# A change to a kernel

A Trainium2 kernel in raw Bass. Each change is traced through the code before it is run; then its result is given, and at the end why.

## The inputs

From the reference program:

~~~python
D_MODEL = 1024
BATCH = 1
SEQ = 512
DEPTH = 1
DA_HEADS = 4
DA_HEAD_DIM = 64
DA_V_DIM = 2 * DA_HEAD_DIM
DA_QK_WIDTH = DA_HEADS * 2 * DA_HEAD_DIM
DA_WIDTH = DA_HEADS * DA_V_DIM
Q_BLOCK = 128
HB_HEADS = 4
HB_HEAD_DIM = 64
HB_WIDTH = HB_HEADS * HB_HEAD_DIM
MAX_NEG_LOGIT = 80.0
GC_HEADS = 4
GC_KEY_DIM = 32
GC_VAL_DIM = 64
GC_KEY_WIDTH = GC_HEADS * GC_KEY_DIM
GC_WIDTH = GC_HEADS * GC_VAL_DIM
GC_GATE_RANK = 16
GC_GATE_NORMALIZER = 16.0
CHUNK = 64
N_BRANCH = 3
D_FF = 4 * D_MODEL
N_MOD = 6
EPS = 1e-6
IN_SIZES = (DA_QK_WIDTH, DA_QK_WIDTH, DA_WIDTH,
            HB_WIDTH, HB_WIDTH, HB_WIDTH, HB_WIDTH, HB_WIDTH,
            GC_KEY_WIDTH, GC_KEY_WIDTH, GC_WIDTH, GC_WIDTH,
            GC_GATE_RANK, GC_GATE_RANK,
            N_BRANCH * D_MODEL)
D_IN = (2 * DA_QK_WIDTH + DA_WIDTH + 5 * HB_WIDTH + 2 * GC_KEY_WIDTH + 2 * GC_WIDTH
        + 2 * GC_GATE_RANK + N_BRANCH * D_MODEL)
DEPTH_2 = 2
N_MIXERS = 2
N_ATTN_LAYERS = (DEPTH_2 + 1) // 2
def setup_inputs(seed=0):
    out = dict(first_inputs(seed))
    for name, value in second_inputs(seed + 1).items():
        if name != "x":
            out[name + "_2"] = value
    return out
def setup_inputs(seed=0):
    import zlib
    import numpy as np
    out = dict(_drawn_inputs(seed))
    spreads = {}
    factors = {'diff_lambda': 2.667,
     'diff_subln_g': 3.711,
     'hgrn_norm_g': 6.04,
     'gla_gate_b': 8.0,
     'gla_norm_g': 7.155,
     'sgu_ln_g_2': 3.682,
     'sgu_ln_b_2': 21.902,
     'ffn_conv_b_2': 3.491,
     'sgu_b_s_2': 4.88}
    for name, (base, spread) in spreads.items():
        noise = np.random.default_rng([zlib.crc32(name.encode()), seed]).standard_normal(out[name].shape)
        drawn = base * np.exp(spread * noise) if base else spread * noise
        out[name] = __import__('jax').numpy.asarray(drawn.astype(out[name].dtype))
    for name, factor in factors.items():
        out[name] = (out[name] * factor).astype(out[name].dtype)
    return out
~~~

## The kernel

This version passes the check below. Parts that the changes do not touch are left out, as marked.

~~~python
import concourse.bass as bass
from concourse import mybir
F32 = mybir.dt.float32
F32R = mybir.dt.float32r
U8 = mybir.dt.uint8
ALU = mybir.AluOpType
ACT = mybir.ActivationFunctionType
AX = mybir.AxisListType.X
ADD, SUB, MUL, MAX, MIN = ALU.add, ALU.subtract, ALU.mult, ALU.max, ALU.min
T = 512
EPS = 1e-6
LAM_INIT = 0.2
KB = 1024
# ... lines 14 to 17 left out
        u.append((tag, [(w, k, n) for k, n in parts], c))
# ... lines 19 to 76 left out
            cols("sgu_w_in_2", "su", full, [(128 * (4 * p + 2 * i), 256)])
        for j in range(4):
            cols("sgu_w_out_2", "dn", [(4 * p, 4)], [(256 * j, 256)])
    ffn(1)
    return u
def unit_size(u):
    return sum(n for _, _, n in u[1]), sum(w for _, w in u[2])
# ... lines 84 to 90 stand in the diff
for _n, _w in VEC:
    VOFF[_n] = (_o, _w)
    _o += _w
NV = _o
# ... lines 95 to 101 stand in the diff
    sems = {e: nc.alloc_semaphore(f"s_{e.lower()}") for e in lists}
    dcount = {}
    def flat(w):
        for t in w:
            if t is None:
                continue
            if isinstance(t, list):
                yield from flat(t)
            else:
                yield t
    def op(e, fn, *waits, inc=True):
        if inc:
            count[e] += 1
        lists[e].append((list(flat(waits)), fn, (sems[e], 1) if inc else None))
        return (e, count[e]) if inc else None
    def dma(e, name, dst, src, *waits):
        if name not in sems:
            sems[name] = nc.alloc_semaphore(f"d_{name}")
            dcount[name] = 0
        dcount[name] += 16
        lists[e].append((list(flat(waits)), lambda g: g.dma_start(dst, src), (sems[name], 16)))
        return (name, dcount[name])
    def pe(fn, *w, inc=True):
        return op("PE", fn, *w, inc=inc)
    def act(o, i, f, *w, **k):
        return op("ACT", lambda g: g.activation(o, i, f, **k), *w)
    def tt(o, a, b, f, *w, e="DVE"):
        return op(e, lambda g: g.tensor_tensor(o, a, b, f), *w)
    def ts(o, a, s1, s2, f1, f2, *w, e="DVE"):
        return op(e, lambda g: (g.tensor_scalar(o, a, s1, s2, f1, f2) if f2 else g.tensor_scalar(o, a, s1, None, f1)), *w)
    def stt(o, a, s, b, f1, f2, *w):
        return op("DVE", lambda g: g.scalar_tensor_tensor(out=o, in0=a, scalar=s, in1=b, op0=f1, op1=f2), *w)
    def cp(o, a, *w, e="DVE"):
        if e == "ACT":
            return act(o, a, ACT.Copy, *w)
        return op(e, lambda g: g.tensor_copy(o, a), *w)
    def recip(o, a, *w):
        return op("DVE", lambda g: g.reciprocal(o, a), *w)
    def mm(o, l, r, st, sp, *w, inc=False):
        return pe(lambda g: g.matmul(o, l, r, start=st, stop=sp), *w, inc=inc)
    base = 16640
    lim = 229344
    def at(name, off, shape, dt=F32):
        n = 4
        for s in shape:
            n *= s
        assert base + off + n <= lim, (name, base + off + n)
        return nc.alloc_sbuf_tensor_at(name, [128] + list(shape), dt, offset=base + off)
    V = at("V", 0, [NV])
# ... lines 151 to 154 left out
    CC = at("CC", o, [8]); o += 32
    SC = at("SC", o, [64]); o += 256
    LB = at("LB", o, [24]); o += 96
    EPSC = at("EPSC", o, [1]); o += 32
    BNS = at("BNS", o, [4, 36]); o += 576
    BNA = at("BNA", o, [4, 2]); o += 32
    o = (o + 63) // 64 * 64
    HHI = at("HHI", o, [8, T], F32R); o += 16 * KB
    HLO = at("HLO", o, [8, T], F32R); o += 16 * KB
    RAWO = o
    RAW = [at(f"RAW{i}", o + 8 * KB * i, [2048]) for i in range(2)]; o += 16 * KB
    WH = [at(f"WH{i}", o + 8 * KB * i, [2048], F32R) for i in range(2)]; o += 16 * KB
    WL = [at(f"WL{i}", o + 8 * KB * i, [2048], F32R) for i in range(2)]; o += 16 * KB
    R = at("R", o, [T]); o += 2 * KB
# ... lines 169 to 172 left out
    PS = nc.alloc_psum_tensor("PS", [128, 8, T], F32)
    def v(name, j=0, n=1):
        a, w = VOFF[name]
        return V[:, a + j:a + j + n]
    ident, ones, bones = v("ident", 0, 128), v("ones", 0, 128), v("bones", 0, 128)
    offs = []
    tot = 0
    for u in units:
        nk, nc_ = unit_size(u)
        offs.append(tot)
        tot += 128 * nk * nc_
    raw_free = [None, None]
    w_free = [[None], [None]]
    nsplit = [0]
    landed, made = {}, {}
    cur, loaded = [0], [0]
    done = set()
    NF = 6
    first = [RAW[0], RAW[1]] + [at(f"FW{i}", RAWO + 16 * KB + 8 * KB * i, [2048]) for i in range(4)]
    def slot(i):
        return first[i] if i < NF else RAW[i % 2]
    def load(i):
        nk, n = unit_size(units[i])
        src = wts[offs[i]:offs[i] + 128 * nk * n].rearrange("(p n) -> p n", p=128)
        landed[i] = dma("SP", f"raw{i}" if i < NF else f"raw{i % 2}", slot(i)[:, 0:nk * n], src,
                        None if i < NF else raw_free[i % 2])
    def split(i):
        nk, n = unit_size(units[i])
        r = RAW[i % 2]
        s = nsplit[0] % 2
        nsplit[0] += 1
        tok = []
        N = nk * n
        frees = []
        for a, b in ((0, N // 2), (N // 2, N)):
            t = act(WH[s][:, a:b], r[:, a:b], ACT.Copy, landed[i], w_free[s])
            t2 = tt(WL[s][:, a:b], r[:, a:b], WH[s][:, a:b].bitcast(F32), SUB, t, w_free[s], e="POOL")
            tok += [t, t2]
            frees.append(t2)
        raw_free[i % 2] = frees
        made[i] = (s, tok, n)
    def ready(j):
# ... lines 215 to 234 stand in the diff
        return made[i]
    bank_free = [None] * 8
    nb = [0]
    ring = [list(range(6))]
    def bank():
        b = ring[0][nb[0] % len(ring[0])]
        nb[0] += 1
# ... lines 242 to 247 stand in the diff
            wh = WH[s][:, k * n + c0:k * n + c0 + 128]
            wl = WL[s][:, k * n + c0:k * n + c0 + 128]
            xh, xl = xs[q]
# ... lines 251 to 257 stand in the diff
    def gemm_nat(b, half, i, tb, ks):
        s, tok, n = w_tiles(i)
        for q, k in enumerate(ks):
            wh = WH[s][:, k * n:k * n + 256]
            wl = WL[s][:, k * n:k * n + 256]
            xh, xl = H[k]
            xh, xl = xh[:, tb * 128:tb * 128 + 128], xl[:, tb * 128:tb * 128 + 128]
# ... lines 265 to 271 stand in the diff
    def free_w(i, t):
        w_free[made[i][0]] = [t]
    K8 = list(range(8))
    def project(tag, evict, tiles=2, xs=None, xtok=None, ks=K8):
        i = unit(tag)
        for m in range(tiles):
            b = bank()
# ... lines 279 to 284 stand in the diff
            b = bank()
            t = gemm_nat(b, 0, i, 2 * g, K8)
            t = gemm_nat(b, 1, i, 2 * g + 1, K8)
            free_w(i, t)
            bank_free[b] = evict(g, PS[:, b, :].rearrange("p (t n) -> p t n", t=2), t)
    def hilo(hi, lo, src, *w, e="DVE"):
        a = act(hi, src, ACT.Copy, *w)
        b_ = tt(lo, src, hi.bitcast(F32), SUB, a, *w, e=e)
        return [a, b_]
    t0n = [0]
    t0_free = [None] * 4
    t0_ring = [[0, 1, 2, 3]]
    def tmp():
        s = t0_ring[0][t0n[0] % len(t0_ring[0])]
        t0n[0] += 1
        return s, T0[s][:, :]
    st = {"sq": None, "ss": None, "r": None, "n": 0}
    def sumsq(src, first, *w):
        if first:
            t = act(SS[:, :], src, ACT.Square, st["ss"], *w)
        else:
            a = act(SQ[:, :], src, ACT.Square, st["sq"], *w)
            t = tt(SS[:, :], SS[:, :], SQ[:, :], ADD, a, st["ss"], e="POOL")
            st["sq"] = t
        st["ss"] = t
        return t
    def sumsq_end():
        t = mm(PS[:, 7, :], ones, SS[:, :], True, True, bank_free[7], st["ss"], inc=True)
        st["ss"] = t
        return t
    def sumsq_pe(src, k, *w):
        n, buf = ("ss", SS) if k % 2 else ("sq", SQ)
        a = act(buf[:, :], src, ACT.Square, st[n], *w)
        t = mm(PS[:, 7, :], ones, buf[:, :], k == 0, k == 7, a, bank_free[7] if k == 0 else None, inc=True)
        st[n] = t
        return t
    def rstd_at(t, b, n, dst):
        t2 = act(dst, PS[:, b, :], ACT.Sqrt, t, st["r"], scale=1.0 / n, bias=EPSC[:, 0:1])
        bank_free[b] = t2
# ... lines 324 to 327 left out
    def norm_to_h(sums, xs, xtok, A, B=None, A2=None):
        r = rstd_at(sums, 7, 1024, R[:, :])
        rr = []
        for k in range(8):
            s, tm = tmp()
            if k % 2 == 0:
                a = stt(tm, xs[k], A(k), R[:, :], MUL, MUL, r, t0_free[s], xtok[k])
                rr.append(a)
                if B is not None:
                    a = act(tm, tm, ACT.Identity, a, bias=B(k))
            else:
                a = tt(tm, xs[k], R[:, :], MUL, r, t0_free[s], xtok[k], e="POOL")
                rr.append(a)
                if B is not None:
                    a = act(tm, tm, ACT.Identity, a, scale=A(k), bias=B(k))
                else:
                    a = act(tm, tm, ACT.Copy, a, scale=A(k))
            tk = hilo(HHI[:, k, :], HLO[:, k, :], tm, a, h_free[0], e="POOL" if k % 4 == 1 else "DVE")
            t0_free[s] = tk
            h_tok[k] = tk
        st["r"] = rr
    h_free = [None]
    def merge(*streams):
        live = [[g, n, 0] for g, n in streams]
        while live:
            x = min(live, key=lambda q: q[2] / q[1])
            try:
                next(x[0])
                x[2] += 1
            except StopIteration:
                if STEPS is not None:
                    STEPS.append(x[2])
                live.remove(x)
# ... lines 361 to 363 left out
    vt = dma("ACT", "vec", V[:, :], vec)
    XO = P0
    X = at("X", XO, [8, T])
    xt_tok = dma("ACT", "x", X[:, :, :], xt.rearrange("p (k t) -> p k t", k=8))
    x_tok = [xt_tok] * 8
    et = op("DVE", lambda g: g.memset(EPSC[:, :], EPS))
    ct = act(CC[:, :], v("c", 0, 8), ACT.Silu, vt)
# ... lines 371 to 395 stand in the diff
    q0 = P0
    QK = at("QK", q0, [4, 2, T])
    OA = at("OA", q0, [4, 2, T], F32R)
    G3 = [at(f"G3{i}", q0 + 4 * KB * i, [2, T]) for i in range(3)]
    VA = at("VA", q0 + 16 * KB, [4, 512])
    VB = at("VB", q0 + 24 * KB, [4, 256])
    ZB = at("ZB", q0 + 28 * KB, [4, T])
    KBt = at("KBt", q0 + 36 * KB, [4, T])
    GB = at("GB", q0 + 44 * KB, [2, T])
    QB = at("QB", q0 + 48 * KB, [4, T])
    OB = at("OB", q0 + 48 * KB, [2, 2, T], F32R)
    QKC = at("QKC", q0 + 56 * KB, [2, 2, T])
# ... lines 408 to 427 left out
    lwt = dma("ACT", "lw", LWT[:, :], mixc[:, NM:NM + LW], x_dead)
    mixt = [dma("ACT", "mixc", MC[:, :], mixc[:, 0:NM], x_dead), cp(MASK[:, 0:896], MF[:, :], dma("ACT", "masks", MF[:, :], masks, x_dead), x_dead)]
# ... lines 430 to 434 left out
    def ev_cqk(m, ps, t):
        s, tm = tmp()
        a = act(tm, ps, ACT.Copy, t, t0_free[s], scale=(32.0 ** -0.5 if m == 0 else 1.0))
        for P in range(2):
            for h2 in range(2):
                for d in range(2):
                    r = 64 * h2 + 32 * d
                    tk = dup(s, 32 * (2 * P + h2), 32, QKC[r:r + 32, P, m, :], f"dup{s}", a, x_dead)
        t0_free[s] = tk
# ... lines 444 to 446 left out
    lr = {}
    def ev_lr(m, ps, t):
        s, tm = tmp()
        tk = cp(T0[s][0:32, :], ps[0:32, :], t, t0_free[s])
        lr["t"] = (s, tk)
        return tk
    project("lr", ev_lr, tiles=1)
    s, tk = lr["t"]
# ... lines 455 to 459 left out
        bank_free[b] = zz
        zc.append(zz)
    t0_free[s] = t
    def ev_nat(dst, e, tok, *wx):
        def f(g, ps, t):
            tk = cp(dst(g), ps, t, *wx, e=e)
            tok.append(tk)
            return tk
        return f
    vc_tok, vb_tok, va_tok = [], [], []
    project_nat("cv", ev_nat(lambda g: VC[:, 2 * g:2 * g + 2, :], "DVE", vc_tok, x_dead))
    g_tok = {}
    def eg(tag, G):
        def f(m, ps, t):
            g_tok[tag, m] = act(G[:, m, :], ps, ACT.Silu, t, x_dead)
            return g_tok[tag, m]
        return f
# ... lines 477 to 483 left out
    for P in range(2):
        pc.append(op("DVE", lambda g, P=P: g.tensor_tensor_scan(PC[:, P, :], RST, PC[:, P, :], 0.0, MUL, ADD), la, mixt))
# ... lines 486 to 489 left out
    a = tt(lb_(0), l0, l0, SUB, vt)
    a = act(lb_(0), lb_(0), ACT.Exp, a)
    b1 = recip(lb_(1), lb_(0), a)
    a = tt(lb_(2), lb_(1), lb_(0), MUL, b1)
    lb = tt(lb_(3), lb_(2), lb_(2), SUB, a)
    omlb = ts(lb_(4), lb_(3), -1.0, 1.0, MUL, ADD, lb)
    L = lambda j: LWT[:, 256 + 64 * j:256 + 64 * j + 64]
    a = tt(L(0), L(0), L(1), MUL, lwt)
    b_ = tt(L(2), L(2), L(3), MUL, lwt)
    a = op("DVE", lambda g: g.reduce_sum(SC[:, 0:1], L(0), AX), a)
    b_ = op("DVE", lambda g: g.reduce_sum(SC[:, 1:2], L(2), AX), b_)
    g3_free = [la, w2s_read, a, b_]
    a = act(SC[:, 0:2], SC[:, 0:2], ACT.Exp, a, b_)
    a = tt(SC[:, 2:3], SC[:, 0:1], SC[:, 1:2], SUB, a)
    lam = ts(SC[:, 2:3], SC[:, 2:3], LAM_INIT, None, ADD, None, a)
    gsub = ts(SC[:, 3:4], v("subln"), 1.0 - LAM_INIT, None, MUL, None, vt)
    def projections():
        nonlocal g3_free
        def ev_bq(m, ps, t):
            s, tm = tmp()
            a = act(tm, ps, ACT.Silu, t, t0_free[s])
            b_ = ts(tm, tm, 0.125, None, MUL, None, a)
            for h2 in range(2):
                for d in range(2):
                    tk = dup(s, 64 * h2, 64, QB[64 * d:64 * d + 64, 2 * m + h2, :], f"dup{s}", b_, x_dead)
            t0_free[s] = tk
            qb_tok[m] = tk
            return a
        for p in range(2):
# ... lines 519 to 531 stand in the diff
            TA, TB, TC = [g_[:, :, :] for g_ in G3]
            sg = act(K_, Z, ACT.Sigmoid, zt, x_dead, scale=-1.0)
            for q in range(2):
                kb_tok[2 * p + q] = ts(K_[:, q, :], K_[:, q, :], lb_(4)[:, 2 * p + q:2 * p + q + 1], None, MUL, None, sg, omlb)
            a1 = act(TA, Z, ACT.Abs, zt, g3_free)
            a2 = act(TA, TA, ACT.Exp, a1, scale=-1.0)
            a3 = act(TA, TA, ACT.Ln, a2, bias=1.0)
            u1 = ts(TB, Z, -1.0, 80.0, MUL, MIN, zt, g3_free)
            m_ = ts(TC, TB, -40.0, 0.0, ADD, MAX, u1, g3_free)
            yield
            u2 = tt(TB, TB, TC, SUB, m_, e="POOL")
            mn = stt(Z, Z, 0.0, TA, MIN, SUB, a3, u1, sg)
            la = tt(Z, Z, TC, ADD, mn, m_)
# ... lines 545 to 547 left out
            for q in range(2):
                h = 2 * p + q
                ar.append(stt(TB[:, q, :], TB[:, q, :], lb_(3)[:, h:h + 1], TC[:, q, :], MUL, ADD, x1, x2, lb))
            ln = act(TB, TB, ACT.Ln, ar)
            yield
            la = tt(Z, Z, TB, ADD, ln, la)
            g3_free = [la]
            for q in range(2):
# ... lines 556 to 572 stand in the diff
    nl = [0]
    nlb = [0]
    def recur(q, k, P, qtok, ktok, ptok, heads, sgn, selb, self_, sc, vt_, vtok):
        sgc, fsel, bsel = v(sgn), v(self_), v(selb)
        P3 = P.rearrange("p (c t) -> p c t", c=4)
        A3 = Am[:, :].rearrange("p (c t) -> p c t", c=4)
        a0 = ts(Am[:, :], P, fsel, None, MUL, None, ptok, fr["A"])
        atok = stt(A3[:, :, 1:128], P3[:, :, 0:127], bsel, A3[:, :, 1:128], MUL, ADD, a0)
# ... lines 581 to 583 left out
        def prepare(lv):
# ... lines 585 to 593 left out
            ref = blocks(P)[:, :, m - 1:m].to_broadcast([128, nbk, 2 * m])
            t = tt(D, blocks(Am[:, :]), ref, SUB, atok, ptok, fr["D"][j], e="POOL")
            areaders.append(t)
# ... lines 597 to 600 left out
            et = [stt(Qo[:, :, lo], Qi[:, :, lo], bsel, D[:, :, lo], MUL, MUL, x1, *w),
                  stt(Ko[:, :, lo], Ki[:, :, lo], fsel, D[:, :, lo], MUL, MUL, x1, *w),
                  stt(Qo[:, :, hi], Qi[:, :, hi], fsel, D[:, :, hi], MUL, MUL, x2, *w),
                  stt(Ko[:, :, hi], Ki[:, :, hi], bsel, D[:, :, hi], MUL, MUL, x2, *w)]
# ... lines 605 to 667 left out
        bank_free[b] = kn
        yield
        for c in range(4):
            for r0, nr, vc, o0 in heads:
                t = mm(PS[r0:r0 + nr, b, 64 * c:64 * c + 64], KN[:, c, r0:r0 + nr], vt_[:, c, vc:vc + 64], True, True,
                       kn, vtok, inc=True)
        fr["KN"] = t
        yield
        U = PS[:, b, 0:256].rearrange("p (c n) -> p c n", c=4)
# ... lines 677 to 685 left out
        bank_free[b] = su
# ... lines 687 to 698 left out
    def branch_out(ps, n, w_, g, gate, gtok, dst, t, ob, *w, cb=6):
        s, tm = tmp()
        a = act(tm, ps, ACT.Square, t, t0_free[s])
        tq, r = rstd(tm, w_, n, R[:, :], a, b=cb)
        t2 = stt(tm, ps, g, R[:, :], MUL, MUL, r, tq)
        bank_free[ob] = t2
        st["r"] = t2
        if gate is not None:
            t2 = tt(tm, tm, gate, MUL, t2, gtok, e="POOL")
        k = hilo(dst[0], dst[1], tm, t2, *w, e="POOL")
        t0_free[s] = k
        return k
    ob_tok = {}
    def gla():
        for P in range(2):
            yield from recur(QKC[:, P, 0, :], QKC[:, P, 1, :], PC[:, P, :], cqk[0], cqk[1], pc[P],
                             [(0, 64, 128 * P, 0), (64, 64, 128 * P + 64, 64)], "sgnc", "bc", "fc", 1.0 / 16.0, VC, vc_tok)
            ob_tok["c", P] = branch_out(PS[:, 7, :], 64, bones, v("gnorm"), GC[:, P, :], g_tok["cg", P],
                                        (OC[:, P, 0, :], OC[:, P, 1, :]), fr["out"], 7, fr["out"])
            yield
    def hgrn():
        for u in range(2):
            for h2 in range(2):
                h = 2 * u + h2
                yield from recur(QB[:, h, :], KBt[:, h, :], ZB[:, h, :], qb_tok[u], kb_tok[h], pz[h],
                                 [(0, 128, 64 * h, 64 * h2)], "sgnh", "bh", "fh", 1.0, VB, vb_tok)
            ob_tok["b", u] = branch_out(PS[:, 7, :], 64, bones, v("hnorm"), GB[:, u, :], g_tok["bg", u],
                                        (OB[:, u, 0, :], OB[:, u, 1, :]), fr["out"], 7, fr["out"])
            yield
# ... lines 728 to 730 left out
    def attention():
# ... lines 732 to 735 left out
        for h in range(4):
            slope = 2.0 ** (-8.0 * (h + 1) / 4)
            wts_tok = []
            for qb in range(4):
# ... lines 740 to 756 left out
                w1 = ts(SB[1][:, :], SB[1][:, :], SC[:, 27:28], SC[:, 2:3], MUL, MUL, r, lam)
                w0 = stt(SB[0][:, :], SB[0][:, :], SC[:, 26:27], SB[1][:, :], MUL, SUB, w1)
# ... lines 759 to 761 left out
                for kb in range(4):
                    t = pe(lambda g, kb=kb: g.transpose(PS[:, 2, 128 * kb:128 * kb + 128], SB[0][:, 128 * kb:128 * kb + 128], ident),
                           w0, bank_free[2], inc=(kb == 3))
                sb_free[0] = t
                wt = act(WT[:, :, 128 * qb:128 * qb + 128], PS[:, 2, :].rearrange("p (k t) -> p k t", k=4), ACT.Copy, t,
                         wt_free, gla_dead)
                bank_free[2] = wt
                wts_tok.append(wt)
                yield
            for kb in range(4):
                t = mm(PS[:, 0, :], VA[:, kb, 128 * h:128 * h + 128], WT[:, kb, :], kb == 0, kb == 3, wts_tok, va_tok,
                       bank_free[0], inc=(kb == 3))
            wt_free = t
            yield
            oa[h] = branch_out(PS[:, 0, :], 128, ones, SC[:, 3:4], None, None, (OA[:, h, 0, :], OA[:, h, 1, :]), t, 0, gsub, t, cb=2)
            yield
    spilled = {}
    def gates():
        a = 8
        sg = [None, None]
        for j in range(4):
            for g in range(3):
                def e(m, ps, t):
                    s = 2 + m
                    c = act(T0[s][:, :], ps, ACT.Copy, t, t0_free[s])
# ... lines 787 to 807 stand in the diff
    ring[0] = list(range(7))
    t0_ring[0] = [0, 1, 2, 3]
    ME = at("ME", q0 + 16 * KB, [8, 2, T], F32R)
    GT = [[at(f"GT{p}{i}", q0 + 64 * KB + 2 * KB * (6 * p + i), [T]) for i in range(6)] for p in range(2)]
    X = at("X2", q0 + 92 * KB, [8, T])
    Xk = [X[:, k, :] for k in range(8)]
    alldone = [oa[h] for h in range(4)] + [ob_tok[k] for k in ob_tok]
    gfree = [[None] * 6 for _ in range(2)]
    gtk = {}
    def reload(j):
        for i in range(6):
            g, m = i // 2, i % 2
            gtk[j, i] = dma("ACT", f"gr{j % 2}{i}", GT[j % 2][i][:, :], spill[8 * g + 2 * j + m], spilled[g, 2 * j + m],
                            gfree[j % 2][i], alldone)
    reload(0)
    xl = dma("ACT", "x", X[:, :, :], xt.rearrange("p (k t) -> p k t", k=8), alldone)
# ... lines 824 to 828 left out
    for j in range(4):
# ... lines 830 to 832 left out
        i = unit("up")
        for m in range(2):
            ts_ = []
            for g, (ks, xs, xk) in enumerate((([0, 1, 2, 3], ox, [oa[h] for h in range(4)]),
                                              ([4, 5], obx, [ob_tok["b", 0], ob_tok["b", 1]]),
                                              ([6, 7], ocx, [ob_tok["c", 0], ob_tok["c", 1]]))):
                b = bank()
                t = gemm(b, i, 128 * m, ks, xs, xk)
                G = GT[j % 2][2 * g + m][:, :]
# ... lines 842 to 874 left out
    TQ = [at(f"TQ{i}", q0 + 64 * KB + 2 * KB * i, [T]) for i in range(4)]
# ... lines 876 to 878 left out
    def mlp_in(p):
        for i in range(4):
            def e1(m, ps, t):
                n = 2 * i + m
                a_, b_ = TQ[n % 2][:, :], TQ[2 + n % 2][:, :]
# ... lines 884 to 904 left out
    prev = [("PE", count["PE"])]
# ... lines 906 to 932 left out
    KS = at("KS", q0 + 76 * KB, [2, T])
    dwt = dma("ACT", "dw", DW[:, :, :], distw.rearrange("p (n k) -> p n k", n=4), prev)
    k2_tok = {}
    def ek(m, ps, t):
        a = act(KS[:, m, :], ps, ACT.Identity, t, prev, bias=v("bk", m))
        for h2 in range(2):
            for d in range(2):
                tk = dma("ACT", f"kdup{m}", K2[64 * d:64 * d + 64, 2 * m + h2, :], KS[64 * h2:64 * h2 + 64, m, :], a, prev)
# ... lines 941 to 944 left out
    def evv(g, ps, t):
        tk = tt(V2[:, 2 * g:2 * g + 2, :], ps, v("bv", 0, 256).unsqueeze(1).to_broadcast([128, 2, 256]), ADD, t, prev)
# ... lines 947 to 967 left out
    def softmax2(h):
        g = h // 4
        r0 = 64 * (h % 2)
        S = S2[h % 2]
        o_ = 24 + 20 * (h % 2)
# ... lines 973 to 984 left out
        bank_free[0] = bank_free[1] = s
# ... lines 986 to 1002 left out
    def out2(h, w):
        g = h // 4
        r0 = 64 * (h % 2)
        S = S2[h % 2]
# ... lines 1007 to 1016 left out
        bank_free[2] = bank_free[3] = pt
# ... lines 1018 to 1025 left out
        if h % 2:
            k = h // 2
            s_, tm = tmp()
# ... lines 1029 to 1059 left out
            def e(m, ps, t):
                k = 2 * j + m
                if first:
                    y_tok[k] = cp(Yk[k], ps, t, y_tok[k], y_dead)
                else:
                    y_tok[k] = tt(Yk[k], ps, Yk[k], ADD, t, y_tok[k])
                if last:
                    sumsq(Yk[k], k == 0, y_tok[k])
                return y_tok[k]
            project("dn", e, xs=xs, xtok=xtok, ks=list(range(len(xs))))
        return [("PE", count["PE"])]
    def ffn(L_):
        prev = [("PE", count["PE"])]
# ... lines 1073 to 1079 left out
        def inner(p):
            toks[p] = []
            for n in range(pieces[p]):
                j = sum(pieces[:p]) + n
                got = {}
                def e(m, ps, t):
                    G = TG[j % 4][:, :]
                    if m == 0:
                        cw = lambda r: v("cw", 66 * L_ + 22 * r + j)
                        a_ = ts(G, ps, cw(2), v("cb", 22 * L_ + j), MUL, ADD, t, tg_free[j % 4], prev)
                        a_ = stt(G[:, 1:T], ps[:, 0:T - 1], cw(1), G[:, 1:T], MUL, ADD, a_)
                        a_ = stt(G[:, 2:T], ps[:, 0:T - 2], cw(0), G[:, 2:T], MUL, ADD, a_)
                        got["g"] = act(G, G, ACT.Gelu_apprx_tanh, a_)
                        return a_
                    a_ = tt(G, ps, G, MUL, t, got["g"])
                    x = hilo(UF[p % 2][:, n, 0, :], UF[p % 2][:, n, 1, :], G, a_, uf_free[p % 2])
                    tg_free[j % 4] = x
                    toks[p].append(x)
                    return a_
                project("fi", e)
# ... lines 1100 to 1104 left out
            uf_free[p % 2] = down(xs, toks[p], p == 0, p == 2)
        pieces_(pieces, None, inner, outer)
        return post_norm(lambda k: v("n_fpost", 8 * L_ + k), L_ == 0)
    sums, y_dead = ffn(0)
    prev = [("PE", count["PE"])]
    norm_to_h(sums, Xk, x_tok, lambda k: v("n_mpre", 8 + k))
    VV = at("VV", q0, [4, 3072])
# ... lines 1112 to 1130 stand in the diff
    for j in range(12):
        def e(g, ps, t):
            a_ = act(VV[:, 2 * g:2 * g + 2, 256 * j:256 * j + 256], ps, ACT.Gelu_apprx_tanh, t, prev)
            vv_tok[2 * g].append(a_)
            vv_tok[2 * g + 1].append(a_)
            return a_
        project_nat("sv", e)
        if j % 2:
            s6 = j // 2
            for tb in range(4):
                vv_tok[tb] = [op("DVE", lambda e_, tb=tb, s6=s6: e_.bn_stats(BNS[:, tb, 6 * s6:6 * s6 + 6],
                                                                             VV[:, tb, 512 * s6:512 * s6 + 512]), vv_tok[tb])]
    for tb in range(4):
        a_ = op("DVE", lambda e_, tb=tb: e_.bn_aggr(BNA[:, tb, :], BNS[:, tb, :]), vv_tok[tb])
        a_ = act(BNA[:, tb, 1:2], BNA[:, tb, 1:2], ACT.Sqrt, a_, bias=EPSC[:, 0:1])
        a_ = recip(BNA[:, tb, 1:2], BNA[:, tb, 1:2], a_)
        vv_tok[tb] = a_
    cut = [0, 384, 3072]
    vn = {}
    for c in range(2):
        for tb in range(4):
# ... lines 1152 to 1179 stand in the diff
        for i in range(2):
            ui = unit("su")
# ... lines 1182 to 1203 stand in the diff
            h_free[0] = [("PE", count["PE"])]
# ... lines 1205 to 1211 stand in the diff
    with nc.Block() as block:
        def emit(e, g):
            seen = {}
            for waits, fn, inc in lists[e]:
                need = {}
                for s, n in waits:
                    need[s] = max(need.get(s, 0), n)
                for s, n in need.items():
# ... lines 1220 to 1223 left out
                if inc:
                    ins.then_inc(*inc)
            if e == "SP":
                g.wait_ge(sems[ot[0]], ot[1])
        @block.sync
        def _(g):
            emit("SP", g)
# ... lines 1231 to 1237 left out
        def _(g):
            emit("DVE", g)
        @block.gpsimd
        def _(g):
            emit("POOL", g)
def kernel(**inputs):
    import numpy as np
# ... lines 1245 to 1247 left out
    I = {k: np.asarray(a) for k, a in inputs.items()}
    def W(name):
        if "." in name:
            n, i = name.split(".")
            return I[n][int(i)]
        return I[name][0]
    parts = []
    for tag, rows, cols in unit_order():
        r = []
        for w, k, n in rows:
            a = W(w)[128 * k:128 * (k + n)]
            a = np.concatenate([a[:, c:c + d] for c, d in cols], axis=1)
            r.append(a.reshape(n, 128, a.shape[1]).transpose(1, 0, 2))
        parts.append(np.concatenate(r, axis=1).reshape(-1))
    wts = np.concatenate(parts)
    f = np.float32
    col = lambda a: np.ascontiguousarray(np.asarray(a).reshape(-1, 128).T)
    rep = lambda a: np.broadcast_to(np.asarray(a).reshape(1, -1), (128, np.asarray(a).size))
    p = np.arange(128)
# ... lines 1267 to 1269 left out
    lg = I["hgrn_lb_logits"][0].reshape(2, 4, 64)
    lbl = np.concatenate([lg[0].T, lg[1].T], axis=0)
    gb = I["gla_gate_b"][0].reshape(2, 2, 2, 32)
    gbias = np.stack([np.stack([gb[:, P, h2] for h2 in range(2)]).reshape(128) for P in range(2)], axis=1)
    w2 = I["gla_gate_w2"][0].reshape(2, 16, 2, 2, 32)
    w2s = np.zeros((128, 2, 2, 2, 32), f)
    for d in range(2):
        w2s[16 * d:16 * d + 16, :, :, d, :] = w2[d]
    bqkv = I["attn_b_qkv_2"][0]
    cw = np.concatenate([col(I["ffn_conv_w_2"][i, r]) for i in range(2) for r in range(3)], axis=1)
    V = {
        "ident": np.eye(128, dtype=f), "ones": np.ones((128, 128), f), "bones": blk.astype(f), "c": col(I["c"]),
        "ada_b": col(I["ada_b"]), "gmix": col(I["norm_mix_g"]), "gmlp": col(I["norm_mlp_g"]), "gfin": col(I["final_norm_g"]),
        "subln": col(I["diff_subln_g"]), "hnorm": np.tile(I["hgrn_norm_g"][0], 2)[:, None],
        "gnorm": np.tile(I["gla_norm_g"][0], 2)[:, None], "lbl": lbl, "gbias": gbias,
# ... lines 1285 to 1291 stand in the diff
    }
    vec = np.concatenate([np.ascontiguousarray(V[n]).reshape(128, w) for n, w in VEC], axis=1)
    t = np.arange(T)
    rst = np.broadcast_to((t % 128 != 0).astype(f), (128, T))
    dist = np.abs(p[:, None] + 384 - np.arange(896)[None, :]).astype(f)
    masks = [(p[:, None] // (2 * m) == p[None, :] // (2 * m)) for m in (32, 16, 8, 4, 2, 1)] + [np.eye(128, dtype=bool)]
    mixc = np.concatenate([rst, dist, w2s.reshape(128, 256), rep(I["diff_lambda"])], axis=1)
    masks = np.concatenate(masks, axis=1).astype(f)
    dd = p[:, None] + 128 - np.arange(256)[None, :]
    far = f(1e30)
    dw = np.where((dd >= 0) & (dd < 128), dd, far).astype(f)
    dw0 = dw.copy()
# ... lines 1304 to 1315 stand in the diff
    args.append(nc.dram_tensor("out_x", (128, 8 * T), _mybir.dt.float32, kind="ExternalOutput").ap())
    args.append(nc.dram_tensor("spill", (24, 128, T), _mybir.dt.float32).ap())
    build(nc, *args)
    r = _run(nc, [arrays], core_ids=[0])
    y = r.results[0]["out_x"]
    return np.ascontiguousarray(y.reshape(128, 8, T).transpose(2, 1, 0).reshape(1, T, 1024))
~~~

## The check

Each version is built for the chip and then run in the instruction-level simulator with its race detector on. The run must end, and the outputs must be finite and agree with the reference within bounds. A version can fail by a data race, a semaphore race, a deadlock, NaN or inf, wrong values, a read of memory that it has not written, or a refusal by the build. The simulator fills memory that was never written with NaN and refuses most reads of bytes that still belong to an earlier tile. The race detector takes semaphore waits and drains, with what follows from them, as order. Queue order serves between TensorE's matmuls and transposes, except in the row-tile case below; on another engine it does not order a compute instruction's write after an earlier compute instruction's read, whatever the distance. It also counts as data races, when nothing orders them, two engines on one PSUM bank and 32-partition quadrant, reads included; two matmuls from different row tiles of one tiling mode into one bank and quadrant; and two Pool instructions in which different Q7 cores both read or both write the same 16 partitions, the cores being counted from each operand's start partition. A wait on an engine's compute instruction covers its earlier compute instructions. Most reads of SBUF or PSUM bytes last written under another tensor's name are refused, padding included.

## Change 1, to the kernel above

~~~diff
--- before.py
+++ after.py
@@ -84,7 +84,7 @@
 VEC = [("ident", 128), ("ones", 128), ("bones", 128), ("c", 8), ("ada_b", 48), ("gmix", 8), ("gmlp", 8),
        ("gfin", 8), ("subln", 1), ("hnorm", 1), ("gnorm", 1), ("lbl", 4), ("gbias", 2),
        ("sgnh", 1), ("sgnc", 1), ("fh", 1), ("bh", 1), ("fc", 1), ("bc", 1),
-       ("bq", 8), ("bk", 2), ("bv", 256), ("bo", 8), ("sinks", 16), ("lng", 24), ("cw", 132), ("cb", 44),
+       ("bq", 8), ("bk", 2), ("bv", 256), ("bo", 8), ("sinks", 16), ("lng", 24), ("lnb", 24), ("cw", 132), ("cb", 44),
        ("n_mpre", 16), ("n_mpost", 16), ("n_fpre", 16), ("n_fpost", 16)]
 VOFF = {}
 _o = 0
@@ -95,7 +95,7 @@
 MIXC = [("rst", 512), ("dist", 896)]
 LW = 512
 NM = sum(w for _, w in MIXC)
-def build(nc, wts, xt, vec, mixc, masks, distw, wst, lnb, bsr, out, spill):
+def build(nc, wts, xt, vec, mixc, masks, distw, wst, bsr, out, spill):
     units = unit_order()
     lists = {e: [] for e in ("PE", "ACT", "DVE", "POOL", "SP")}
     count = {e: 0 for e in lists}
@@ -215,20 +215,25 @@
         if j < len(units) and loaded[0] == j and (j < NF or (j - NF in done if j < NF + 2 and j - NF < 2 else j - 2 in done)):
             load(j)
             loaded[0] = j + 1
-    def unit(tag):
+    def ahead(i):
+        for j in range(i, min(i + 3, len(units))):
+            ready(j)
+            near = j <= i + 1 or (j == i + 2 and units[i + 1][0] == "ada")
+            if near and j in landed and j not in made and units[j][0] != "ada" and (j == i or nsplit[0] - used[0] < 1):
+                split(j)
+                done.add(j)
+        ready(i + 2)
+        ready(i + 3)
+    def unit(tag, late=False):
         i = cur[0]
         assert units[i][0] == tag, (units[i][0], tag)
         cur[0] += 1
-        for j in range(i, min(i + 3, len(units))):
-            ready(j)
-            if j in landed and j not in made and units[j][0] != "ada" and j <= i + (2 if i + 1 < len(units) and units[i + 1][0] == "ada" else 1):
-                if j == i or nsplit[0] - used[0] < 2:
-                    split(j)
-                    done.add(j)
-        ready(i + 2)
-        ready(i + 3)
         if units[i][0] != "ada":
             used[0] += 1
+            if i not in made:
+                ahead(i)
+        if not late:
+            ahead(i)
         return i
     used = [0]
     def w_tiles(i):
@@ -242,6 +247,8 @@
         return b
     H = [(HHI[:, k, :], HLO[:, k, :]) for k in range(8)]
     h_tok = [None] * 8
+    def N_(i):
+        return unit_size(units[i])[0] * unit_size(units[i])[1]
     def gemm(b, i, c0, ks, xs, xtok, start=True, stop=True):
         s, tok, n = w_tiles(i)
         for q, k in enumerate(ks):
@@ -251,7 +258,7 @@
             o_ = PS[:, b, 0:T]
             f = start and q == 0
             l = q == len(ks) - 1
-            mm(o_, wh, xh, f, False, bank_free[b] if f else None, tok if q == 0 else None, xtok[q])
+            mm(o_, wh, xh, f, False, bank_free[b] if f else None, tok[0:2] if q == 0 else tok[2:4] if 2 * (k + 1) * n > N_(i) else None, xtok[q])
             mm(o_, wh, xl, False, False)
             t = mm(o_, wl, xh, False, stop and l, inc=l)
         return t
@@ -265,7 +272,7 @@
             o_ = PS[:, b, half * 256:half * 256 + 256]
             f = q == 0
             l = q == len(ks) - 1
-            mm(o_, xh, wh, f, False, bank_free[b] if f else None, tok if f else None, h_tok[k])
+            mm(o_, xh, wh, f, False, bank_free[b] if f else None, tok[0:2] if f else tok[2:4] if 2 * (k + 1) * n > N_(i) else None, h_tok[k])
             mm(o_, xl, wh, False, False)
             t = mm(o_, xh, wl, False, l, inc=l)
         return t
@@ -279,6 +286,30 @@
             t = gemm(b, i, 128 * m, ks, xs or H, xtok or h_tok)
             free_w(i, t)
             bank_free[b] = evict(m, PS[:, b, :], t)
+    def project_g(tag, evict, step=2, tiles=2):
+        i = unit(tag, late=True)
+        for m in range(tiles):
+            b = bank()
+            for q in range(0, 8, step):
+                t = gemm(b, i, 128 * m, K8[q:q + step], H[q:q + step], h_tok[q:q + step], start=(q == 0), stop=(q + step == 8))
+                if m == 0 and q + step >= 4 and q < 4:
+                    ahead(i)
+                yield
+            free_w(i, t)
+            bank_free[b] = evict(m, PS[:, b, :], t)
+            yield
+    def project_nat_g(tag, evict):
+        i = unit(tag, late=True)
+        for g in range(2):
+            b = bank()
+            for hh in range(2):
+                t = gemm_nat(b, hh, i, 2 * g + hh, K8)
+                if g == 0 and hh == 0:
+                    ahead(i)
+                yield
+            free_w(i, t)
+            bank_free[b] = evict(g, PS[:, b, :].rearrange("p (t n) -> p t n", t=2), t)
+            yield
     def project_nat(tag, evict):
         i = unit(tag)
         for g in range(2):
@@ -371,25 +402,38 @@
     Xk = [X[:, k, :] for k in range(8)]
     for k in range(8):
         xs0 = sumsq_pe(Xk[k], k, xt_tok, et)
-    def ada(a):
+    def ada(a, vec_=True):
         i = unit("ada")
         r = slot(i)
         b = bank()
-        for m in range(2):
-            for k in range(8):
-                t = mm(PS[:, b, m:m + 1], r[:, k * 256 + m * 128:k * 256 + m * 128 + 128], CC[:, k:k + 1],
-                       k == 0, k == 7, landed[i], ct, bank_free[b], inc=(k == 7))
+        if vec_:
+            s, tm = tmp()
+            ac = tm[:, 0:256]
+            t = ts(ac, r[:, 0:256], CC[:, 0:1], None, MUL, None, landed[i], ct, t0_free[s])
+            for k in range(1, 8):
+                t = stt(ac, r[:, k * 256:k * 256 + 256], CC[:, k:k + 1], ac, MUL, ADD, t)
+            tr = t
+            for m in range(2):
+                t = mm(PS[:, b, m:m + 1], ac[:, 128 * m:128 * m + 128], ones[:, 0:1], True, True, t, bank_free[b], inc=True)
+            t0_free[s] = t
+        else:
+            for m in range(2):
+                for k in range(8):
+                    t = mm(PS[:, b, m:m + 1], r[:, k * 256 + m * 128:k * 256 + m * 128 + 128], CC[:, k:k + 1],
+                           k == 0, k == 7, landed[i], ct, bank_free[b], inc=(k == 7))
+            tr = t
         if i >= NF:
-            raw_free[i % 2] = [t]
+            raw_free[i % 2] = [tr]
         elif i < 2:
-            raw_free[i] = [t]
+            raw_free[i] = [tr]
         else:
-            w_free[(i - 2) % 2].append(t)
+            w_free[(i - 2) % 2].append(tr)
         done.add(i)
         bank_free[b] = tt(MOD[:, 2 * a:2 * a + 2], PS[:, b, 0:2], v("ada_b", 2 * a, 2), ADD, t, vt)
         return bank_free[b]
+    m1 = []
     for a in range(8):
-        m1 = ada(a)
+        m1.append(ada(a, a not in (1, 4, 7)))
     am = stt(AM[:, :], MOD[:, 8:16], 1.0, v("gmix", 0, 8), ADD, MUL, m1)
     norm_to_h(xs0, Xk, [[am, xt_tok]] * 8, lambda k: AM[:, k:k + 1], lambda k: MOD[:, k:k + 1])
     x_dead = h_tok[7]
@@ -519,13 +563,13 @@
             def ez(m, ps, t):
                 z_tok[p, m] = cp(ZB[:, 2 * p + m, :], ps, t, x_dead)
                 return z_tok[p, m]
-            project("bz", ez)
+            yield from project_g("bz", ez)
             yield
         for p in range(2):
             if p == 0:
-                project("bq", ev_bq)
+                yield from project_g("bq", ev_bq)
             else:
-                project_nat("bv", ev_nat(lambda g: VB[:, 2 * g:2 * g + 2, :], "DVE", vb_tok, x_dead))
+                yield from project_nat_g("bv", ev_nat(lambda g: VB[:, 2 * g:2 * g + 2, :], "DVE", vb_tok, x_dead))
             yield
             zt = [z_tok[p, 0], z_tok[p, 1]]
             Z, K_ = ZB[:, 2 * p:2 * p + 2, :], KBt[:, 2 * p:2 * p + 2, :]
@@ -556,17 +600,17 @@
                 h = 2 * p + q
                 pz[h] = op("DVE", lambda g, h=h: g.tensor_tensor_scan(ZB[:, h, :], RST, ZB[:, h, :], 0.0, MUL, ADD), la, mixt)
             yield
-        project("bg", eg("bg", GB))
+        yield from project_g("bg", eg("bg", GB))
         yield
         for i in range(2):
-            project_nat("av", ev_nat(lambda g: VA[:, 2 * g:2 * g + 2, 256 * i:256 * i + 256], "ACT", va_tok, x_dead))
+            yield from project_nat_g("av", ev_nat(lambda g: VA[:, 2 * g:2 * g + 2, 256 * i:256 * i + 256], "ACT", va_tok, x_dead))
             yield
         for i in range(2):
             for n, tag in enumerate(("aq", "ak")):
                 def e(m, ps, t):
                     qk_tok[n, 2 * i + m] = cp(QK[:, 2 * i + m, n, :], ps, t, x_dead, g3_free, e="ACT" if n else "DVE")
                     return qk_tok[n, 2 * i + m]
-                project(tag, e)
+                yield from project_g(tag, e)
                 yield
     qk_tok = {}
     fr = {"A": None, "D": [None, None], "Q": [None, None], "S": [None, None], "KH": None, "KN": None, "ST": None, "TD": None}
@@ -787,21 +831,15 @@
                     spilled[g, 2 * j + m] = dma("SP", f"spill{m}", spill[8 * g + 2 * j + m], T0[s][:, :], c)
                     t0_free[s] = spilled[g, 2 * j + m]
                     return c
-                i = unit("gate")
-                for m in range(2):
-                    b = bank()
-                    t = gemm(b, i, 128 * m, K8, H, h_tok)
-                    free_w(i, t)
-                    bank_free[b] = e(m, PS[:, b, :], t)
-                    yield
+                yield from project_g("gate", e)
                 for _ in range(2 if g == 0 else 1):
                     mod_tok[0] = ada(a)
                     a += 1
                     yield
     mod_tok = {}
-    merge((gla(), 56), (projections(), 17))
+    merge((gla(), 56), (projections(), 110))
     ring[0] = [3]
-    merge((hgrn(), 108), (attention(), 76), (gates(), 40))
+    merge((hgrn(), 108), (attention(), 76), (gates(), 136))
     m2 = mod_tok[0]
     h_free[0] = [("PE", count["PE"])]
     af = stt(AF[:, :], MOD[:, 32:40], 1.0, v("gmlp", 0, 8), ADD, MUL, m2)
@@ -1112,19 +1150,18 @@
     US = [at(f"US{i}", q0 + 48 * KB + 4 * KB * i, [2, T], F32R) for i in range(4)]
     WS = at("WS", q0 + 64 * KB, [8, 128])
     RSB = at("RSB", q0 + 68 * KB, [8, 128])
-    UT = [at(f"UT{i}", q0 + 72 * KB + 2 * KB * i, [T]) for i in range(2)]
-    QS = [R[:, 128 * i:128 * i + 128] for i in range(2)]
+    BSB = at("BSB", q0 + 72 * KB, [8, 128])
+    QS = [R[:, 128 * i:128 * i + 128] for i in range(4)]
     wst_tok = dma("ACT", "ws", WS[:, :, :], wst.rearrange("p (g t) -> p g t", g=8), prev)
     cz = []
     for g in range(8):
         cz.append(op("POOL", lambda e, g=g: e.affine_select(out=WS[:, g, :], in_=WS[:, g, :], compare_op=ALU.is_ge,
                                                             fill=0.0, base=0, pattern=[[1, 128]], channel_multiplier=-1), wst_tok))
-    rs_tok = [dma("ACT", "bs", RSB[1:2, :, :], bsr.rearrange("o (g t) -> o g t", g=8), prev)]
+    rs_tok = [dma("ACT", "bs", BSB[:, :, :], bsr.rearrange("p (g t) -> p g t", g=8), prev)]
     for hh in range(2):
         for g in range(4):
-            t = mm(PS[0:1, 6, 128 * g:128 * g + 128], ones[:, 0:1], WS[:, 4 * hh + g, :], True, True, cz,
-                   bank_free[6], inc=True)
-        tk = cp(RSB[0:1, 4 * hh:4 * hh + 4, :], PS[0:1, 6, :].rearrange("p (g t) -> p g t", g=4), t, prev)
+            t = mm(PS[:, 6, 128 * g:128 * g + 128], ones, WS[:, 4 * hh + g, :], True, True, cz, bank_free[6], inc=True)
+        tk = cp(RSB[:, 4 * hh:4 * hh + 4, :], PS[:, 6, :].rearrange("p (g t) -> p g t", g=4), t, prev)
         bank_free[6] = tk
         rs_tok.append(tk)
     vv_tok = [[] for _ in range(4)]
@@ -1152,28 +1189,21 @@
             x = VV[:, tb, cut[c]:cut[c + 1]]
             vn[tb, c] = ts(x, x, BNA[:, tb, 0:1], BNA[:, tb, 1:2], SUB, MUL, vv_tok[tb])
     ring[0] = [0, 1, 2, 3]
-    LR2 = [R[:, 256 + 128 * i:384 + 128 * i] for i in range(2)]
-    lr_free = [st["r"], st["r"]]
     us_free = [prev] * 4
-    ut_free = [None, None]
-    qs_free = [st["r"], st["r"]]
+    qs_free = [st["r"]] * 4
     mixed = {}
     def mix(j):
-        s_, g = j % 2, j // 3
-        l_ = dma("SP", f"lr{s_}", LR2[s_][0:2, :], lnb[:, 128 * j:128 * j + 128], lr_free[s_], prev)
-        t1 = mm(PS[:, 6, 0:128], LR2[s_][0:2, :], RSB[0:2, g, :], True, True, l_, rs_tok, bank_free[6], inc=True)
-        lr_free[s_] = t1
-        c_ = act(QS[s_][:, :], PS[:, 6, 0:128], ACT.Copy, t1, qs_free[s_], prev)
-        bank_free[6] = c_
-        b = 4 + s_
+        q, g = j % 4, j // 3
+        c_ = stt(QS[q], RSB[:, g, :], v("lnb", j), BSB[:, g, :], MUL, ADD, rs_tok, qs_free[q])
+        b = 4 + j % 2
         for c in range(4):
             t2 = mm(PS[:, b, 128 * c:128 * c + 128], VV[:, c, 128 * j:128 * j + 128], WS[:, g, :], True, True,
                     vn[c, 0 if j < 3 else 1], cz, bank_free[b], inc=(c == 3))
         s_s, tm = tmp()
         x = stt(tm.rearrange("p (c t) -> p c t", c=4), PS[:, b, :].rearrange("p (c t) -> p c t", c=4), v("lng", j),
-                QS[s_][:, :].unsqueeze(1).to_broadcast([128, 4, 128]), MUL, ADD, t2, c_, t0_free[s_s])
+                QS[q].unsqueeze(1).to_broadcast([128, 4, 128]), MUL, ADD, t2, c_, t0_free[s_s])
         bank_free[b] = x
-        qs_free[s_] = x
+        qs_free[q] = x
         mixed[j] = (s_s, tm, x)
     for p in range(6):
         tk = []
@@ -1182,22 +1212,18 @@
             for m in range(2):
                 j = 4 * p + 2 * i + m
                 b = bank()
-                if j:
-                    t = gemm(b, ui, 128 * m, K8, H, h_tok)
-                    mix(j)
-                else:
-                    t = gemm(b, ui, 128 * m, K8, H, h_tok)
-                    mix(j)
+                t = gemm(b, ui, 128 * m, K8, H, h_tok)
+                mix(j)
                 free_w(ui, t)
-                U = UT[j % 2][:, :]
-                a_ = act(U, PS[:, b, :], ACT.Gelu_apprx_tanh, t, ut_free[j % 2], prev)
+                u_, U = tmp()
+                a_ = act(U, PS[:, b, :], ACT.Gelu_apprx_tanh, t, t0_free[u_])
                 bank_free[b] = a_
                 s_s, tm, x = mixed[j]
-                x = tt(U, U, tm, MUL, x, a_)
-                t0_free[s_s] = x
+                x = tt(tm, U, tm, MUL, x, a_, e="POOL")
+                t0_free[u_] = x
                 n = 2 * i + m
-                y = hilo(US[n][:, 0, :], US[n][:, 1, :], U, x, us_free[n])
-                ut_free[j % 2] = y
+                y = hilo(US[n][:, 0, :], US[n][:, 1, :], tm, x, us_free[n])
+                t0_free[s_s] = y
                 tk.append(y)
         xs = [(US[n][:, 0, :], US[n][:, 1, :]) for n in range(4)]
         if p == 5:
@@ -1205,7 +1231,7 @@
             ring[0] = list(range(4))
         us_free = [down(xs, tk, p == 0, p == 5)] * 4
     ring[0] = list(range(7))
-    st["r"] = [lr_free, qs_free]
+    st["r"] = qs_free
     sums, y_dead = post_norm(lambda k: v("n_mpost", 8 + k), True)
     ffn(1)
     ot = dma("SP", "out", out.rearrange("p (k t) -> p k t", k=8), X[:, :, :], x_tok)
@@ -1285,7 +1311,7 @@
         "sgnh": np.where(fh, 1, -1).astype(f)[:, None], "sgnc": np.where(fc, 1, -1).astype(f)[:, None],
         "fh": fh.astype(f)[:, None], "bh": (~fh).astype(f)[:, None], "fc": fc.astype(f)[:, None], "bc": (~fc).astype(f)[:, None],
         "bq": col(bqkv[:1024]), "bk": col(bqkv[1024:1280]), "bv": rep(bqkv[1280:]),
-        "bo": col(I["attn_b_o_2"]), "sinks": rep(I["attn_sinks_2"]), "lng": col(I["sgu_ln_g_2"]), "cw": cw,
+        "bo": col(I["attn_b_o_2"]), "sinks": rep(I["attn_sinks_2"]), "lng": col(I["sgu_ln_g_2"]), "lnb": col(I["sgu_ln_b_2"]), "cw": cw,
         "cb": np.concatenate([col(I["ffn_conv_b_2"][i]) for i in range(2)], axis=1),
         "n_mpre": col(I["norm_mix_pre_2"]), "n_mpost": col(I["norm_mix_post_2"]),
         "n_fpre": col(I["norm_ffn_pre_2"]), "n_fpost": col(I["norm_ffn_post_2"]),
@@ -1304,12 +1330,11 @@
     dw0[:, :128] = far
     distw = np.concatenate([dw0, dw, dw, dw], axis=1)
     wst = I["sgu_w_s_2"][0].transpose(2, 0, 1).reshape(128, 1024)
-    lnb = np.concatenate([I["sgu_ln_b_2"], np.ones((1, 3072), f)], axis=0)
-    bsr = I["sgu_b_s_2"][0].reshape(1, 1024)
+    bsr = rep(I["sgu_b_s_2"][0])
     xt = I["x"][0].T.reshape(8, 128, T).transpose(1, 0, 2).reshape(128, 8 * T)
     nc = _bacc.Bacc("TRN2", target_bir_lowering=False, num_devices=1)
     arrays, args = {}, []
-    for name, a in (("wts", wts), ("xt", xt), ("vec", vec), ("mixc", mixc), ("masks", masks), ("distw", distw), ("wst", wst), ("lnb", lnb), ("bsr", bsr)):
+    for name, a in (("wts", wts), ("xt", xt), ("vec", vec), ("mixc", mixc), ("masks", masks), ("distw", distw), ("wst", wst), ("bsr", bsr)):
         a = np.ascontiguousarray(a)
         arrays[f"in_{name}"] = a
         args.append(nc.dram_tensor(f"in_{name}", a.shape, _mybir.dt.from_np(a.dtype), kind="ExternalInput").ap())
~~~

### Trace

1. The hunks in order.
- `VEC` gains `("lnb", 24)`, so V grows by 96 bytes. `build` loses its `lnb` argument.
- `unit` is split into `ahead(i)` and `unit(tag, late)`, touching RAW, WH/WL, `nsplit`, `used` and `done`.
- `N_` is new. `gemm` and `gemm_nat` wait on `tok[0:2]` at q == 0, and on `tok[2:4]` only at other q.
- `project_g` and `project_nat_g` are new generators.
- `ada` gains a DVE form that uses a T0 slot; `m1` becomes a list.
- `bz`, `bq`, `bv`, `bg`, `av`, `aq`, `ak` and `gate` use the generators. Merge weights become 110 and 136.
- The SGU part: BSB replaces UT, RSB is filled on 128 partitions, QS has 4 slots, `mix` builds its bias on DVE, U comes from T0, and one multiply moves to POOL.
- The host side supplies `lnb` columns and a replicated `bsr`.

2. Space. V holds 1033 floats before and 1057 after, so 4132 and 4228 bytes. With the 64-byte rounding of `o`, the growth is 64 or 128 bytes. The tail allocations in lines 151-154 and 169-172 are left out, so the total cannot be formed. BSB takes q0+72 KB to 76 KB, inside the old span of 108 KB reached by X2.

3. Can `ahead` split into a slot whose reader is not yet emitted? Take unit i already made: `used[0] += 1` gives nsplit == used. In `project_g` at m = 0, q = 2, `ahead(i)` sees 0 < 1 and splits i+1 into the other slot. That slot belonged to i-1, whose last `free_w` was emitted before `unit` took i. After the split, nsplit - used is 1, so a further split is blocked. If i is not made, `j == i` splits it, then i+1 goes in the other slot. That closes.

4. Loads. Ada units 0-7: load 6 needs 0 in `done`, load 7 needs 1, load 8 needs 6. `ada(7)` runs `ahead(7)`, loads 8 behind `raw_free[0]` = unit 6's `tr`, and splits it. `w_free[0]` then holds the readers of units 2 and 4, whose bytes are WH0 and WL0. In `gates` with g == 0 there are two adas. The first cannot load i+3 because i+1 is not in `done`; the second loads and splits it. No `landed` entry is missing.

5. The DVE `ada`. `ts` writes 256 columns of T0, seven `stt` accumulate, each waiting on the previous `t`. Two fp32 matmuls against `ones[:, 0:1]` sum partitions into columns m. `t0_free[s] = t` holds the PE reader, and `tr` is the last DVE read of the raw slot. `ones` is ordered through `ct`, which waits on `vt`. The values equal the old 16 matmuls.

6. SGU bias. RSB gets the column sums of masked WS on every partition, and `stt` forms RSB * lnb[j] + BSB with g = j // 3, the same as the old two-row product. `rs_tok` covers both DMA and copies, and `qs_free` starts from `st["r"]`, the readers of R. `tm` is multiplied in place on POOL, in SBUF only. `t0_free[u_] = x` and `t0_free[s_s] = y` release both slots after their readers. With four slots and two per tile, no slot is reused early.

7. The narrowed weight wait. `split` writes two halves: a = 0..N/2 gives tok[0] (ACT) and tok[1] (POOL), a = N/2..N gives tok[2] and tok[3]. For 8 k-tiles of 256, N = 2048, and the second half starts at k = 4. In `gemm`, the wait is `tok[0:2] if q == 0 else tok[2:4] if 2 * (k + 1) * n > N_(i) else None`. With ks = 0..7: k = 0 waits the first half, and k = 4 has q = 4 and 2560 > 2048, so it waits the second. `gemm_nat` always gets K8, so it is sound. For `dn` with ks from 0, k = 2 of 4 waits the second half.

8. Is q == 0 always in the first half? No. `project_g` calls `gemm` with `K8[q:q + step]`. The third call has ks = [4, 5]. There local q = 0 and k = 4, so the wait is `tok[0:2]`, yet `wh` is columns 1024.. of WH[s]. In the call before it, k = 3 gives 2048 > 2048, false. So no wait on `tok[2:4]` precedes the k = 4 matmuls; the first such wait is at k = 5, behind them. The old code waited on all of `tok` at each q == 0.

9. The merge block with `up` has the same shape: `([4, 5], obx, ...)` and `([6, 7], ocx, ...)` start at k = 4 and k = 6. Group 0 covers k = 0..3 and never waits the second half. Group 1's first matmuls read WH and WL at k = 4 with only the first-half tokens.

10. Could other waits cover tok[2] and tok[3]? A PE wait on a later POOL instruction would. In the gla and hgrn merges, the DVE operands depend on POOL's D, so many units are covered by chance. After the two adas of g == 0, the split sits only about three gate steps before k = 4. Bank 3's wait there is on the DVE add of MOD, which follows neither split half. Cover then depends on whether the other streams' PE waits reach a POOL op emitted after the split; `prepare` and the attention steps are partly left out. For successive `up` units the eviction lines 842-874 are left out too, and a bank_free on an eviction read need not follow POOL's second subtraction. Nothing printed supplies the edge by design.

11. Weighing. Splitting, loading, ada and SGU bias close. The fault is a PE read of WH/WL second-half columns against ACT's copy and POOL's subtraction, unordered wherever no incidental wait covers it. With dozens of such calls, one uncovered is likely. The forecast is a data race at a k = 4 matmul; the doubt is incidental cover in the unseen lines.

Verdict before the run: it fails with a data race (chance of passing: 27 in 100).

### Result

The version failed with a data race.

~~~text
RaceCondition: Single-core race (core 0)
READ(WH0_63) without proper synchronization with prior op WRITE(WH0_63) which is Activation instruction #59, but this READ is only synchronized with Activation instructions through #58.
Prior Instruction I-12587 : ACT Activation out=[dt.float32r@WH0_63_set+1024:[[2048, 128], [1, 1024]]] in=[dt.float32@RAW0_61_set+1024:[[2048, 128], [1, 1024]], 0, 1, 0] func=ActivationFunctionType.Copy  update:S[s_act]++1
Current Instruction I-1002 :  PE Matmult out=[dt.float32@PS_set+1536:[[4096, 128], [1, 512]]] in=[dt.float32r@HHI_59_set+2048:[[4096, 128], [1, 512]], dt.float32r@WH0_63_set+1024:[[2048, 128], [1, 128]]] start_tensor_calc=False stop_tensor_calc=False tile_size=(128, 128) tile_position=(0, 0) 
~~~

## Trying a fix

Step 8 found it. `WH0_63` at +1024 and `HHI_59` at +2048 are k = 4; `start_tensor_calc=False` fits the `[4, 5]` call. ACT #59 is the second-half copy, while `tok[0:2]` likely reaches #58. Repairing `gemm` also mends step 9's `up` calls.

~~~diff
--- before.py
+++ after.py
@@ -259,5 +259,5 @@
             f = start and q == 0
             l = q == len(ks) - 1
-            mm(o_, wh, xh, f, False, bank_free[b] if f else None, tok[0:2] if q == 0 else tok[2:4] if 2 * (k + 1) * n > N_(i) else None, xtok[q])
+            mm(o_, wh, xh, f, False, bank_free[b] if f else None, tok[0:2] if q == 0 else None, tok[2:4] if 2 * (k + 1) * n > N_(i) else None, xtok[q])
             mm(o_, wh, xl, False, False)
             t = mm(o_, wl, xh, False, stop and l, inc=l)
~~~

Every `gemm` tile that reaches past N/2 now waits on both writers of the second half, whatever its local q, and the first tile still waits on the first half. No allocation or semaphore count changes, and the added tokens are emitted before their readers. `gemm_nat` always begins at k = 0 and needs no change. The remaining doubt is a second fault: `project_g` holds a PSUM bank across yields, and the bank choice in `recur` is left out. Chance of passing: 72 in 100.

The patched version passed the check.

The patched version passed, so the missing second-half wait was the fault behind the message and no other fault that the check sees stood behind it. The forecast's doubt about banks held across yields did not come true in this run. It was not run on a chip. The patch cures the fault and keeps the half-wise waits and generators; matmuls on the first half still need not wait for the second. The `up` calls pass through the same line, though no run tested them alone.

## Why change 1 failed

A matmul's weight wait has to follow the half of WH and WL that it reads, set by the global k, and not its place in the call. The rule comes from `split`, which writes each half with its own ACT and POOL instruction. Before the change each call's q == 0 waited on all of `tok`, so a call could start at any k. The race rule is the checker's; the architecture page of the Trainium skill says that engines synchronise only through semaphores, so a chip could multiply by old weights too (not run).

The trace in hindsight. The forecast was right. Step 8 decided it. Recounted, its numbers hold, as do 1033 and 1057 floats in step 2 and the load order in step 4.

Step 10 rested on a guess and left-out lines. It looked for the uncovered place in `gates`; an ACT count of only 59 makes an early unit in `projections` likely instead. The result settles its open doubt: incidental waits did not cover every unit. The `up` calls of step 9 have the same gap at k = 4, with cover there partly unprinted; the patched version has it closed, since they use the mended line of `gemm`.

To carry over. When one wait on a whole buffer is narrowed to waits per half, and the loop runs as several calls, cut by the same change or before it, check for each call that the half which its first trip reads has been waited for, in that call or earlier on the same engine. The half is given by the global index and not by the local one.
